# A change to a kernel

A Trainium2 kernel in Tile. Each change is traced through the code before it is run; then its result is given, and at the end why.

## The inputs

From the reference program:

~~~python
D_MODEL = 1024
BATCH = 1
SEQ = 128
DEPTH = 2
DEC_BATCH = 1
DEC_SEQ = 1024
PAST_LEN = 256
GRID_W = 64
N_EVEN = (DEPTH + 1) // 2
N_ODD = DEPTH // 2
HALF = D_MODEL // 2
S5_P = 16
S5_G = HALF // S5_P
S5_N = 64
S5_DT_MIN = 0.001
S5_DT_MAX = 0.1
DA_DK = 64
DA_DV = 2 * DA_DK
DA_HEADS = HALF // DA_DV
ROPE_THETA = 10000.0
ROPE_F = DA_DK // 4
Q_BLOCK = 128
SC_WIDTH = 3
LRU_WIDTH = HALF
LRU_BLOCKS = 8
LRU_BS = LRU_WIDTH // LRU_BLOCKS
LRU_CONV = 4
LRU_C = 8.0
D_FF = 2816
FFN_CONV = 3
AB_IN = 4 * HALF
CD_IN = 3 * HALF + 2 * LRU_WIDTH
EPS = 1e-6
kernel_name = "hybrid_s5_diffattn_shortconv_rglru_dit_step"
~~~

The reference program's inputs, by name, type and shape:

~~~text
x_prompt: float32 [1, 128, 1024]
x_sample: float32 [1, 1024, 1024]
cache_attn_k: float32 [1, 1, 256, 4, 2, 64]
cache_attn_v: float32 [1, 1, 256, 4, 128]
state_s5: float32 [1, 1, 2, 2, 32, 64]
state_rglru: float32 [1, 1, 2, 512]
c: float32 [1, 1024]
c_ctx: float32 [1024]
w_mod: float32 [2, 1024, 6144]
b_mod: float32 [2, 6144]
norm_g: float32 [2, 4, 1024]
w_in_ab: float32 [1, 1024, 2048]
w_out_ab: float32 [1, 1024, 1024]
s5_lam_re: float32 [1, 2, 32, 64]
s5_lam_im: float32 [1, 2, 32, 64]
s5_log_dt: float32 [1, 2, 32]
s5_b: float32 [1, 2, 2, 32, 64, 16]
s5_c: float32 [1, 2, 2, 32, 16, 64]
s5_d: float32 [1, 512]
s5_w_glu: float32 [1, 512, 512]
s5_b_glu: float32 [1, 512]
da_lam: float32 [1, 4, 64]
da_g: float32 [1, 128]
w_in_cd: float32 [1, 1024, 2560]
w_out_cd: float32 [1, 1024, 1024]
sc_conv_w: float32 [1, 3, 512]
lru_conv_w: float32 [1, 4, 512]
lru_conv_b: float32 [1, 512]
lru_w_a: float32 [1, 2, 8, 64, 64]
lru_b_a: float32 [1, 2, 512]
lru_w_x: float32 [1, 2, 8, 64, 64]
lru_b_x: float32 [1, 2, 512]
lru_lam: float32 [1, 2, 512]
ffn_w_up: float32 [2, 1024, 5632]
ffn_conv_w: float32 [2, 3, 5632]
ffn_conv_b: float32 [2, 5632]
ffn_w_down: float32 [2, 2816, 1024]
~~~

## The kernel

This version passes the check below. Parts that the changes do not touch are left out, as marked.

~~~python
import itertools
import math
from contextlib import ExitStack
import numpy as np
import concourse.bass as bass
import concourse.tile as tile
from concourse import mybir
F32 = mybir.dt.float32
F32R = mybir.dt.float32r
AF = mybir.ActivationFunctionType
OP = mybir.AluOpType
AX = mybir.AxisListType
PSUM = bass.MemoryType.PSUM
DRAM = bass.MemoryType.DRAM
T = 1152
TS = 1024
NT = 9
D = 1024
NFB = 22
# ... lines 20 to 27 left out
class Whole:
    def __init__(self, hh, hl):
        self.h = hh, hl
    def put(self, k, t, q, ps, sc, sh):
        nc = k.nc
        h = k.cv.tile([128, 4, 128], F32, tag="cv", name=k.nm("h"))
# ... lines 34 to 39 left out
class Blocks:
# ... lines 41 to 48 left out
    def put(self, k, t, q, ps, sc, sh):
        nc = k.nc
        V, G, A = nc.vector, nc.gpsimd, nc.scalar
# ... lines 52 to 58 left out
        if t * 128 + 128 > HT and q:
            cs = slice(max(t * 128 - HT, 0), t * 128 + 128 - HT)
            R = lambda x: self.raw[x][:, :, cs]
            t1, t2 = (k.cv.tile([128, 4, 128], F32, tag="cv", name=k.nm("t"))[:, :, :cs.stop - cs.start] for _ in range(2))
# ... lines 63 to 67 left out
    def rest(self, k):
        nc = k.nc
        V, G, A = nc.vector, nc.gpsimd, nc.scalar
        new = lambda n, tag=None: (k.big if tag else k.big2).tile([128, 4, HT], F32R, tag=tag or "big2", name=k.nm(n))
# ... lines 72 to 81 left out
        temp = lambda: [t[:, i] for t in [k.mid.tile([128, 2, HT], F32, tag="cc", bufs=4, name=k.nm("tf")) for _ in range(2)] for i in range(2)]
# ... lines 83 to 122 left out
class K:
    def __init__(self, tc, a, o, ctx):
        self.tc, self.nc, self.a, self.o = tc, tc.nc, a, o
        self.P = lambda name, bufs, **kw: tc.tile_pool(name=name, bufs=bufs, **({} if kw.get("space") == DRAM else {"reuse_waits": "tile"}), **kw)
        self.dram = {}
        self.lastw, self.wdma = None, []
        P = lambda name, bufs, **kw: ctx.enter_context(self.P(name, bufs, **kw))
# ... lines 130 to 132 left out
    def nm(self, s="t"):
        self._n += 1
        return f"{s}_{self._n}"
# ... lines 136 to 144 left out
    def mm3(self, ps, xs, ys, first=True, last=True):
        nc = self.nc
        n = len(xs)
        for i in range(n):
            (xh, xl), (yh, yl) = xs[i], ys[i]
            for j, (x, y) in enumerate(((xh, yh), (xh, yl), (xl, yh))):
                nc.tensor.matmul(ps, x, y, start=first and i == 0 and j == 0, stop=last and i == n - 1 and j == 2)
# ... lines 152 to 161 left out
    def split_w(self, src, shape, eng=None):
        raw = self.wr.tile(shape, F32, tag="wr", name=self.nm("wr"))
# ... lines 164 to 167 left out
        self.wdma.append(i)
# ... lines 169 to 208 left out
        bufs = {"bufs": 2} if tag == "V" else {}
# ... lines 210 to 230 left out
    def mod_pe(self, l, js, psp, rowp, tag, cols=None):
        nc, a = self.nc, self.a
        for j in js:
            for h in range(2):
                ps = psp.tile([2, 512], F32, tag="ps", name=self.nm("mps"))
                for q in range(4):
                    wt = self.wr.tile([128, 2, 512], F32, tag="wr", name=self.nm("wm"))
                    nc.sync.dma_start(wt, a["w_mod"][l, q * 256:(q + 1) * 256, j * D + h * 512:j * D + h * 512 + 512]
                                      .rearrange("(k p) c -> p k c", p=128))
                    for i in range(2):
                        k = q * 2 + i
                        nc.tensor.matmul(ps, self.sil[:, k:16:8], wt[:, i], start=k == 0, stop=k == 7)
# ... lines 243 to 245 left out
    def mod_cols(self, l, js, pool, ptag, psp, tag, bufs):
        nc = self.nc
        out = []
        for j in js:
# ... lines 250 to 255 left out
            out.append(c)
        return out
    def mod_dve(self, l, j, h0, w, pool, psp, pstag, rowp, tag):
        nc, a = self.nc, self.a
        acc = [pool.tile([128, w], F32, tag="macc", bufs=2, name=self.nm("macc")) for _ in range(2)]
        for k in range(8):
            wt = pool.tile([128, w], F32, tag="mw", bufs=3, name=self.nm("mw"))
            nc.sync.dma_start(wt, a["w_mod"][l, k * 128:(k + 1) * 128, j * D + h0:j * D + h0 + w])
            for v in range(2):
                s = self.sil[:, v * 8 + k:v * 8 + k + 1]
                if k == 0:
                    nc.vector.tensor_scalar(acc[v], wt, s, None, op0=OP.mult)
                else:
                    nc.vector.scalar_tensor_tensor(acc[v], wt, s, acc[v], op0=OP.mult, op1=OP.add)
# ... lines 270 to 302 left out
    def pre(self, t, x, tmp, cols, H):
# ... lines 304 to 307 left out
        for q in range(2):
# ... lines 309 to 312 left out
            H.put(self, t, q, ps, sc, sh)
# ... lines 314 to 503 left out
    def s5_prep(self, b, psp):
# ... lines 505 to 508 left out
        Q = lambda tag, shape: self.SP.tile(list(shape), F32, tag=tag, bufs={"et": 2, "b": 5, "d": 4}[tag], name=self.nm(tag))
# ... lines 510 to 580 left out
        W = self.SC.tile([128, G_, 2, 128], F32, tag="W", bufs=2, name=self.nm("W"))
# ... lines 582 to 591 left out
    def s5_main(self, b, tabs, psp):
# ... lines 593 to 599 left out
        lo, up = slice(64, 128), slice(0, 64)
# ... lines 601 to 620 left out
        for r, xi in ((1, x[2]), (0, x[0])):
            V.tensor_tensor(xi[up, :, 0], xi[up, :, 0], self.rin[up, r, g0:g0 + G_], op=OP.add)
            V.tensor_tensor(xi[lo, :, 127], xi[lo, :, 127], self.rin[lo, r, g0:g0 + G_], op=OP.add)
            X = S([128, 578], "X")
            V.tensor_tensor_scan(X[up, 2:578], fl(R)[up], fl(xi)[up], 0.0, op0=OP.mult, op1=OP.add)
            V.tensor_tensor_scan(X[lo, 0:576][:, ::-1], fl(R)[lo][:, ::-1], fl(xi)[lo][:, ::-1], 0.0,
                                 op0=OP.mult, op1=OP.add)
            G.tensor_copy(self.fs[up, r, g0:g0 + G_], X[up, 145:145 + 144 * 3 + 1:144])
            G.tensor_copy(self.fs[lo, r, g0:g0 + G_], X[lo, 128:128 + 144 * 3 + 1:144])
            w = X[:, 1:577].rearrange("q (g c) -> q g c", c=144)
            G.tensor_copy(w[up, :, 0], self.ini[up, r, g0:g0 + G_])
            G.memset(w[up, :, 128:129], 0.0)
            G.tensor_copy(w[lo, :, 127], self.ini[lo, r, g0:g0 + G_])
            G.memset(w[lo, :, 143:144], 0.0)
            v.append(w)
        v1, v0 = v
        y = []
        for e0, e1, op in ((E[0], E[1], OP.subtract), (E[1], E[0], OP.add)):
# ... lines 639 to 642 left out
            y.append(y0)
# ... lines 644 to 675 left out
    def glu(self, gp, pin):
# ... lines 677 to 684 left out
        def load(i):
            if i < 16:
                q, k = blocks[i]
                y = tile("y", NY)
                nc.sync.dma_start(y.rearrange("p (j c) -> p j c", j=8), ys[k, :, :, q * 36:q * 36 + 36])
                Y[i] = y.rearrange("p (j c) -> p c j", j=8)
# ... lines 691 to 695 left out
        def raw(i):
            if i < 8:
                r = tile("s", NS)[:, :256]
                nc.sync.dma_start(r, a["s5_w_glu"][0, i % 4 * 128:i % 4 * 128 + 128, i // 4 * 256:i // 4 * 256 + 256])
                raws.append(r)
# ... lines 701 to 706 left out
        for i in range(4):
            W.append([gp.tile([128, 512], F32R, tag="w", bufs=8, name=self.nm("gw")) for _ in "hl"])
        for i in range(NS):
            raw(i)
        for i in range(NY):
            load(i)
# ... lines 713 to 727 left out
        for q in range(4):
            for m in range(4):
# ... lines 730 to 741 left out
                self.sigs.append(pin(nc.scalar.activation(sg, ps, AF.Sigmoid, bias=bg[:, m:m + 1])))
                pin(nc.vector.tensor_tensor(v(sg), Y[q * 4 + m], v(sg), op=OP.mult))
                load(q * 4 + m + NY)
# ... lines 745 to 773 left out
    def phase_a(self):
        nc, a = self.nc, self.a
        with ExitStack() as ctx:
            P = lambda name, bufs, **kw: ctx.enter_context(self.P(name, bufs, **kw))
            self.small = P("smalla", 4)
            big = P("biga", 2)
            self.wr = P("wr", 4)
# ... lines 781 to 786 left out
            with ExitStack() as tctx:
                PT = lambda name, bufs, **kw: tctx.enter_context(self.P(name, bufs, **kw))
# ... lines 789 to 799 left out
            QT = self.QT
            w = a["w_in_ab"][0]
            def block(b):
                us = self.scratch(f"us{b}", [128, 8, 144])
                uj = QT.tile([128, 8, 144], F32, tag="Q", name=self.nm("uj"))
                W = self.wcol(w, b * 128)
# ... lines 806 to 814 left out
            with ExitStack() as tctx:
                PT = lambda name, bufs, **kw: tctx.enter_context(self.P(name, bufs, **kw))
# ... lines 817 to 823 left out
                for b in range(8):
                    if b < 7:
                        tabs[b + 1] = self.s5_prep(b + 1, psp)
                    with self.tc.high_priority(offset=80):
# ... lines 828 to 841 left out
    def ctx_kv(self, psp):
        nc, a = self.nc, self.a
        QT = self.QT
# ... lines 845 to 856 left out
        cv = QT.tile([128, 2, 512], F32, tag="Q", name="cv")
        nc.sync.dma_start(cv, a["cache_attn_v"][0, 0].rearrange("(b t) h e -> t b (h e)", t=128))
        ch = QT.tile([128, 2, 512], F32, tag="Q", name="cvh")
        nc.scalar.activation(ch.bitcast(F32R), cv, AF.Copy)
        nc.vector.tensor_tensor(cv, cv, ch, op=OP.subtract)
        for x, y in ((0, ch), (1, cv)):
            nc.sync.dma_start(vh[x, 0:256].rearrange("(b t) e -> t b e", t=128), y)
    def qkv_v(self, hh, hl, psp):
        nc, a = self.nc, self.a
        QT = self.QT
        w = a["w_in_ab"][0]
        vh = self.scratch("vh", [2, self.KS, 512])
        for q in range(2):
            c0 = 1536 + q * 256
            cs = slice(q * 256, q * 256 + 256)
            W = [self.split_w(w[k * 512:(k + 1) * 512, c0:c0 + 256].rearrange("(k p) c -> p k c", p=128), [128, 4, 256])
# ... lines 873 to 887 left out
    def qkv_qk(self, hh, hl, psp, fill):
        nc, a = self.nc, self.a
        QT = self.QT
# ... lines 891 to 895 left out
        for h in range(4):
            for nme, off in (("k", 1024), ("q", 512)):
                W = self.wcol(w, off + h * 128)
# ... lines 899 to 941 left out
    def attn(self):
# ... lines 943 to 945 left out
        with ExitStack() as ctx:
            P = lambda name, bufs, **kw: ctx.enter_context(self.P(name, bufs, **kw))
# ... lines 948 to 952 left out
            wt = P("wt", 3)
            hctx = [ctx.enter_context(ExitStack()) for _ in range(3)]
            SP = lambda i, name, bufs, **kw: hctx[i].enter_context(self.P(name, bufs, **kw))
# ... lines 956 to 985 left out
            for h in range(4):
                for i in range(8):
                    units.append((h, i * 128, 0, 1280, i // 2, i % 2))
                units.append((h, TS, 1280, 128, 4, 0))
            heads, us = {}, []
            for t in units:
# ... lines 992 to 994 left out
                us.append(u)
# ... lines 996 to 998 left out
            def S(u, m):
                A = u.A[m] = psA.tile([128, 1536], F32, tag="A", name=self.nm("sA"))
# ... lines 1001 to 1021 left out
            def T_(u, b):
                if b == 0:
                    u.w = us[us.index(u) - 1].w if u.i else [wt.tile([128, 10, 256], F32R, tag=f"w{x}", name=self.nm("w" + x)) for x in "hl"]
# ... lines 1025 to 1035 left out
            def H(u, b, act):
# ... lines 1037 to 1059 left out
            def V(u):
# ... lines 1061 to 1066 left out
                done.append(u)
# ... lines 1068 to 1088 left out
                if pu:
                    todo.append((pu, of[:, w:w + 2]))
# ... lines 1091 to 1131 left out
            for k in range(N + 3):
# ... lines 1133 to 1136 left out
                if us[k + 1:] and us[k + 1].h == 2 and us[k + 1].c == 4:
                    hctx[1].close()
                    self.mctx = self.late.enter_context(ExitStack())
                    glu = self.glu(self.mctx.enter_context(self.P("gp", 1, side="right")), pin)
                    next(glu)
                if k == N - 1:
                    hctx[2].close()
                    hctx[0].close()
                    wo = self.mctx.enter_context(self.P("wo", 7, side="right"))
# ... lines 1146 to 1148 left out
                    self.psG = self.mctx.enter_context(self.P("psG", 4, space=PSUM, side="right"))
# ... lines 1150 to 1152 left out
                do(H, k - 2, 8, False)
                do(C, k, 1)
                do(H, k - 2, 0, False)
# ... lines 1156 to 1162 left out
                do(H, k - 2, 4, True)
# ... lines 1164 to 1174 left out
                if u and (u.i or u.c == 4):
                    vs.append(V(u))
# ... lines 1177 to 1182 left out
    def rows_cols(self, srcs, psp, tag, out):
# ... lines 1184 to 1188 left out
        for b in range(0, len(rows), 128):
            m = min(128, len(rows) - b)
            r = self.mid.tile([128, 128], F32, tag="mid", name=self.nm("rows"))
# ... lines 1192 to 1211 left out
    def out_split(self, raws, W, sigs=None):
        nc = self.nc
        C = self.C1.tile([128, 8, D], F32R, tag="C1", name=self.nm("Wo"))
# ... lines 1215 to 1227 left out
    def mixer_out(self, l, W, xin, xout, H, keep={}):
# ... lines 1229 to 1232 left out
        for t in range(NT):
# ... lines 1234 to 1237 left out
            yr = self.mid.tile([128, 8, 128], F32, tag="mid", name=self.nm("yr"))
# ... lines 1239 to 1242 left out
            x = self.mid.tile([128, D], F32, tag="mid", name=self.nm("x"))
# ... lines 1244 to 1246 left out
            yh, yl = (self.mid.tile([128, 8, 128], F32R, tag="mid", name=self.nm(n)) for n in ("yh", "yl"))
# ... lines 1248 to 1254 left out
            for ks in groups:
                for h in range(2):
                    sl = slice(h * 512, h * 512 + 512)
                    self.mm3(ps[h], [(yh[:, k], yl[:, k]) for k in ks], [[x[:, sl] for x in W[k]] for k in ks],
                             first=ks[0] == 0, last=ks[-1] == 7)
# ... lines 1260 to 1262 left out
            self.pre(t, x, tmp, cols, H)
    def mod_piece(self, l, j, h0, w=256):
        self.mod_dve(l, j, h0, w, self.mp, self.pt, "pt", self.rp, "r")
    def ffn(self, l, hh, hl, acc, back):
        nc = self.nc
        w_up, w_down = self.a["ffn_w_up"][l], self.a["ffn_w_down"][l]
        cst = self.cvc[l]
        pend = []
        for fb in range(NFB):
            mh = self.mid.tile([128, T], F32R, tag="mid", name=self.nm("mh"))
            ml = self.mid.tile([128, T], F32R, tag="mid", name=self.nm("ml"))
            W = [self.wcol(w_up, b * 128) for b in (fb, NFB + fb)]
            for c, (i0, i1, o0, o1) in enumerate(CHF):
                no = o1 - o0
                g = []
                for s in range(2):
                    b = fb + s * NFB
                    cw = [cst[:, j * 44 + b:j * 44 + b + 1] for j in range(4)]
                    cc = self.cv.tile([128, 386], F32, tag="cv", name=self.nm("cc"))
                    def use(ps, i0_, i1_):
                        q = o0 - i0
                        nc.scalar.activation(cc[:, :no], ps[:, q:q + no], AF.Identity, bias=cw[3], scale=cw[1])
                        def tap(oa, ob, j, d):
                            nc.vector.scalar_tensor_tensor(
                                cc[:, oa - o0:ob - o0], ps[:, oa + d - i0:ob + d - i0], cw[j],
                                cc[:, oa - o0:ob - o0], op0=OP.mult, op1=OP.add)
                        if c == 0:
                            tap(1, 385, 0, -1)
                            tap(0, 385, 2, 1)
                        elif c == 1:
                            tap(385, 769, 0, -1)
                            tap(385, 769, 2, 1)
                        else:
                            tap(769, 1024, 0, -1)
                            tap(1025, 1152, 0, -1)
                            tap(769, 1023, 2, 1)
                            tap(1024, 1151, 2, 1)
                        if s == 0:
                            nc.scalar.activation(cc[:, :no], cc[:, :no], AF.Gelu_apprx_tanh)
                    self.proj(W[s], hh, hl, self.ps, "ps", ((i0, i1),), use)
                    g.append(cc)
                nc.vector.tensor_tensor(g[1][:, :no], g[0][:, :no], g[1][:, :no], op=OP.mult)
                nc.scalar.activation(mh[:, o0:o1], g[1][:, :no], AF.Copy)
                nc.vector.tensor_tensor(ml[:, o0:o1], g[1][:, :no], f(mh[:, o0:o1]), op=OP.subtract)
            pend.append((mh, ml, fb))
            if back:
                self.mod_piece(*back.pop(0))
            if fb == NFB - 3:
                self.down(pend[:1], acc, w_down)
                pend = pend[1:]
            elif fb % 2 == 0 and 2 <= fb < NFB - 3:
                self.down(pend[:2], acc, w_down)
                pend = pend[2:]
            if back:
                self.mod_piece(*back.pop(0))
        self.down(pend, acc, w_down)
    def down(self, grp, acc, w_down):
        nc = self.nc
        W = [self.split_w(w_down[fb * 128:(fb + 1) * 128, :], [128, D], nc.gpsimd) for _, _, fb in grp]
        for t in range(NT):
            ts = slice(t * 128, t * 128 + 128)
            for h in range(2):
                ps = self.pd.tile([128, 512], F32, tag="pd", name=self.nm("dps"))
                sl = slice(h * 512, h * 512 + 512)
                self.mm3(ps, [(mh[:, ts], ml[:, ts]) for mh, ml, _ in grp], [(wh[:, sl], wl[:, sl]) for wh, wl in W])
                if grp[0][2] == 0:
                    nc.vector.tensor_copy(acc[t][:, sl], ps)
                else:
                    nc.vector.tensor_tensor(acc[t][:, sl], acc[t][:, sl], ps, op=OP.add)
    def ffn_end(self, acc, xin, ga, xout, cols, H):
        nc = self.nc
        for t in range(NT):
            p, g = (self.wr, "wr") if t % 2 else (self.nrm, "n")
            x = p.tile([128, D], F32, tag=g, name=self.nm("x"))
            nc.sync.dma_start(x, xin[t * 128:t * 128 + 128])
            y = acc[t]
            rs = self.rstd(self.sumsq([y], self.junk), D)
            g = ga[t == 8]
            for i, p in enumerate(g):
                sl = slice(i * D // len(g), (i + 1) * D // len(g))
                nc.vector.scalar_tensor_tensor(y[:, sl], y[:, sl], rs, p, op0=OP.mult, op1=OP.mult)
            nc.vector.tensor_tensor(y, y, x, op=OP.add)
            nc.sync.dma_start(xout[t * 128:t * 128 + 128], y)
            self.pre(t, y, x, cols, H)
    def pair(self, raw, eng, pool, tag, bufs=None):
        p = pool.tile([128, 2] + list(raw.shape)[1:], F32R, tag=tag, name=self.nm("wp"), **({"bufs": bufs} if bufs else {}))
# ... lines 1349 to 1367 stand in the diff
        def split(n, i):
            u = fbs[n]
            if i == 0:
                u.s = wt("s", "s", 1)
# ... lines 1372 to 1378 stand in the diff
                tt(G, w["S4"], w["12"], w["S2"], OP.subtract)
                tt(G, w["S3"], w["11"], w["21"], OP.subtract)
        def prod(n, i):
            u = fbs[n]
            x = PRODS[i][1]
            ps = u.bank[i] = self.bank2("sps")
            y = H[x]
            steps = [(u.p[i][:, w, k], y[j][:, k]) for k in range(4) for w, j in ((0, 0), (0, 1), (1, 0))]
            for m, (w, z) in enumerate(steps):
                for c in range(2):
                    nc.tensor.matmul(ps[:, c, :W2], w, z[:, c * W2:c * W2 + W2], start=m == 0, stop=m == len(steps) - 1)
        def evict(n, i):
            u = fbs[n]
            ps = u.bank[i][:, :, :W2]
            new = lambda tag, m: self.mid.tile([128, 2, HT], F32, tag=tag, bufs=2, name=self.nm(m))
            if i == 1:
                X, U = new("xu", "X"), new("xu", "U")
                u.x, u.y, u.u2, u.u3 = two(X[:, 0]), two(X[:, 1]), two(U[:, 0]), two(U[:, 1])
                A.activation(u.y, ps, AF.Copy)
            elif i == 2:
                A.activation(u.x, ps, AF.Copy)
                tt(V, u.u2, u.x, u.bank[0][:, :, :W2], OP.add)
                u.C = [new("C", "C")]
                u.c11, u.c12 = two(u.C[0][:, 0]), two(u.C[0][:, 1])
                tt(G, u.c12, u.u2, u.y, OP.add)
            elif i == 3:
                tt(V, u.c12, u.c12, ps, OP.add)
            elif i == 4:
                tt(V, u.c11, u.x, ps, OP.add)
            elif i == 5:
                tt(V, u.u3, u.u2, ps, OP.add)
                u.C.append(new("C", "C"))
                tt(G, two(u.C[1][:, 1]), u.u3, u.y, OP.add)
            elif i == 6:
                tt(V, two(u.C[1][:, 0]), u.u3, ps, OP.add)
        order = [(0, i) for i in range(6)]
        for n in range(1, NFB):
            order += [(n, 0), (n - 1, 6)] + [(n, i) for i in range(1, 6)]
# ... lines 1417 to 1427 stand in the diff
                split(*order[m + 2])
            prod(n, i)
            if m == 0:
                H.rest(self)
            if i == 5:
                rests.append(self.up_rest(l, n, fbs[n].C))
            if rests and next(rests[0], 1):
                rests.pop(0)
            evict(n, i)
            if i == 6 and n + 2 < NFB:
                load(n + 2)
            if m == len(order) - 2:
                early()
        for r in rests:
            for _ in r:
                pass
    def up_rest(self, l, fb, C):
        nc = self.nc
        cst = self.cvc[l]
        g = []
        def row(s):
            b = fb + s * NFB
            cw = [cst[:, j * 44 + b:j * 44 + b + 1] for j in range(4)]
            src = C[s].rearrange("p n c -> p (n c)")
            cc = self.mid.tile([128, T], F32, tag="cc", bufs=4, name=self.nm("cc"))
            g.append(cc)
            nc.scalar.activation(cc, src, AF.Identity, bias=cw[3], scale=cw[1])
            yield
            for j, d in ((0, -1), (2, 1)):
                for s0, s1 in ((0, TS), (TS, T)):
                    o0, o1 = s0 + max(0, -d), s1 - max(0, d)
                    nc.vector.scalar_tensor_tensor(cc[:, o0:o1], src[:, o0 + d:o1 + d], cw[j], cc[:, o0:o1], op0=OP.mult, op1=OP.add)
                yield
        yield from row(0)
        nc.scalar.activation(g[0], g[0], AF.Gelu_apprx_tanh)
        yield from row(1)
        h, m = g
        nc.vector.tensor_tensor(m, h, m, op=OP.mult)
        (nc.gpsimd if fb == NFB - 1 else nc.sync).dma_start(self.scratch(f"m{l}", [NFB, 128, T])[fb], m)
        yield
    GROUPS = (range(0, 8), range(8, 15), range(15, 22))
    def down_w(self, l, fb):
        nc = self.nc
        raw = self.wrd.tile([128, D], F32, tag="wr", name=self.nm("wr"))
        nc.sync.dma_start(raw, self.a["ffn_w_down"][l, fb * 128:fb * 128 + 128])
        pool, tag = (self.wd0, "wd0") if fb < 4 or 15 <= fb < 19 else (self.wd1, "wd1")
        self.Wd[fb] = self.pair(raw, nc.gpsimd if fb % 2 else nc.vector, pool, tag)
    def down_rows(self, l, gi, t):
        fbs = self.GROUPS[gi]
        r = self.wrd.tile([128, len(fbs), 128], F32, tag="wr", name=self.nm("mr"))
        self.nc.sync.dma_start(r, self.scratch(f"m{l}", [NFB, 128, T])[fbs[0]:fbs[-1] + 1, :, t * 128:t * 128 + 128].rearrange("f p t -> p f t"))
        return r
    def down2(self, l, rows, finish):
        nc = self.nc
        W, acc = self.Wd, []
        todo = list(range(8, NFB))
        for fb in range(4, 8):
            self.down_w(l, fb)
        for gi, fbs in enumerate(self.GROUPS):
            n = len(fbs)
            for ts in ((0, 1),) + tuple((t,) for t in range(2, NT)) if gi == 0 else tuple((t,) for t in range(NT)):
                mts = [self.pair(rows.pop((gi, t)) if (gi, t) in rows else self.down_rows(l, gi, t), nc.vector, self.dm, "dm") for t in ts]
                pss = [self.bank2("dps") for _ in ts]
                for i, fb in enumerate(fbs):
                    for ps, mt in zip(pss, mts):
                        for j, (x, y) in enumerate(((0, 0), (1, 0), (0, 1))):
                            for h in range(2):
                                nc.tensor.matmul(ps[:, h], mt[:, x, i], W[fb][:, y, h * 512:h * 512 + 512],
                                                 start=i == 0 and j == 0, stop=i == n - 1 and j == 2)
                for t, ps in zip(ts, pss):
                    pv = ps.rearrange("p h c -> p (h c)")
                    if gi == 0:
                        acc.append(self.acc.tile([128, D], F32, tag="acc", name=self.nm("acc")))
                        nc.scalar.activation(acc[t], pv, AF.Copy)
                    else:
                        nc.vector.tensor_tensor(acc[t], acc[t], pv, op=OP.add)
                    if todo and todo[0] < self.GROUPS[min(gi + 1, 2)][-1] + 1:
                        self.down_w(l, todo.pop(0))
                    if gi == 2:
                        finish(t, acc[t], pv)
    def bank2(self, name):
        return self.ps.tile([128, 2, 512], F32, tag="ps", name=self.nm(name))
    def ffn_fin(self, t, y, junk, xin, ga, out):
        nc = self.nc
        x = self.wrd.tile([128, D], F32, tag="wr", name=self.nm("x"))
# ... lines 1513 to 1535 left out
    def mixer1(self, hh, hl):
        nc, a = self.nc, self.a
        V, A = nc.vector, nc.scalar
# ... lines 1539 to 1543 left out
        M = lambda dt=F32, n="t": self.mid.tile([128, T], dt, tag="mid", name=self.nm(n))
# ... lines 1545 to 1552 left out
        def P(c0, use):
            self.proj(self.wcol(w, c0), hh, hl, self.ps, "ps", CH, use)
# ... lines 1555 to 1564 left out
        def lru_branch(j):
            L = self.C1.tile([128, 6, T], F32, tag="C1", name=self.nm("L"))
# ... lines 1567 to 1577 left out
            for d in range(2):
# ... lines 1579 to 1584 left out
                t = A.activation(t_, r, AF.Tanh, scale=self.hc[:, d * 4 + j:d * 4 + j + 1])
                if j < 3:
                    self.behind(t, s)
                A.activation(r, r, AF.Exp, scale=self.nc8[:, d * 4 + j:d * 4 + j + 1])
                V.scalar_tensor_tensor(m_, r, 1.0, t_, op0=OP.add, op1=OP.mult)
                i = A.activation(t_, t_, AF.Sqrt)
                if d == 0:
                    self.behind(A.activation(self.junk[:, 0:1], self.ones, AF.Sigmoid), i)
                V.scalar_tensor_tensor(t_, r, 1.0, t_, op0=OP.add, op1=OP.mult)
                V.tensor_scalar(r, m_, -1.0, 1.0, op0=OP.mult, op1=OP.add)
                nc.gpsimd.tensor_tensor(i_, i_, xc, op=OP.mult)
                V.tensor_tensor(i_, i_, t_, op=OP.mult)
                h0 = self.h1c[:, d * 4 + j:d * 4 + j + 1]
                c0 = 0 if d == 0 else TS - 1
                c1 = TS if d == 0 else T - 1
                V.scalar_tensor_tensor(i_[:, c0:c0 + 1], r[:, c0:c0 + 1], h0, i_[:, c0:c0 + 1], op0=OP.mult, op1=OP.add)
                V.memset(r[:, c0:c0 + 1], 0.0)
                V.memset(r[:, c1:c1 + 1], 0.0)
                hd = tm[4] if d == 0 else m_
                if d == 0:
                    V.tensor_tensor_scan(hd, r, i_, 0.0, op0=OP.mult, op1=OP.add)
                    V.tensor_copy(self.lfin[:, j:j + 1], hd[:, T - 1:T])
                else:
                    V.tensor_tensor_scan(hd[:, ::-1], r[:, ::-1], i_[:, ::-1], 0.0, op0=OP.mult, op1=OP.add)
                    V.tensor_copy(self.lfin[:, 4 + j:5 + j], hd[:, TS:TS + 1])
                hsd.append(hd)
            g = M()
            P(2048 + j * 128, lambda ps, i0, i1: A.activation(g[:, i0:i1], ps, AF.Gelu_apprx_tanh))
            nc.gpsimd.tensor_tensor(hsd[0], hsd[0], hsd[1], op=OP.add)
            V.tensor_tensor(g, hsd[0], g, op=OP.mult)
            emit(4 + j, g)
        for j in range(4):
            lru_branch(j)
            conv_branch(j)
        ps = self.pt.tile([128, 512], F32, tag="pt", name="lfps")
        nc.tensor.transpose(ps[0:8, 0:128], self.lfin, self.id)
        ft = self.junk[:8, :128]
        V.tensor_copy(ft, ps[0:8, 0:128])
        nc.gpsimd.dma_start(self.o["o_lru"][0, 0].rearrange("d (j p) -> (d j) p", p=128), ft)
        return {k: keep[k] for k in list(keep)[-2:]}
    def lru_consts(self):
        nc, a = self.nc, self.a
        self.lruc = self.const([128, 64], "lruc")
        v = lambda x: x.rearrange("a b -> (a b)")
        self.rows_cols([(v(a["lru_lam"][0]), 8), (v(a["lru_b_a"][0]), 8), (v(a["lru_b_x"][0]), 8), (v(a["sc_conv_w"][0]), 12),
                        (v(a["lru_conv_w"][0]), 16), (a["lru_conv_b"][0], 4), (v(a["state_rglru"][0, 0]), 8)],
                       self.pt, "pt", self.lruc)
        self.h1c = self.lruc[:, 56:64]
        c8 = self.softplus_c(self.lruc[:, 0:8])
        self.hc, self.nc8 = self.const([128, 8], "hc"), self.const([128, 8], "nc8")
        self.ts(c8, 0.5, out=self.hc)
        self.ts(c8, -1.0, out=self.nc8)
        self.lfin = self.const([128, 8], "lfin")
    def gate_w(self, j):
        nc, a = self.nc, self.a
        raw = self.wr.tile([128, 4, 128], F32, tag="wr", name=self.nm("lwr"))
        nc.gpsimd.memset(raw, 0.0)
        for d in range(2):
            for s, nme in enumerate(("lru_w_a", "lru_w_x")):
                for q in range(2):
                    nc.scalar.dma_start(raw[q * 64:q * 64 + 64, d * 2 + s, q * 64:q * 64 + 64], a[nme][0, d, j * 2 + q])
        return self.split(raw, [128, 4, 128])
    def phase_c(self, late):
        nc, a = self.nc, self.a
        with ExitStack() as ctx:
            P = lambda name, bufs, **kw: ctx.enter_context(self.P(name, bufs, **kw))
            self.cst = P("cst2", 1)
            self.small = P("smallc", 4)
            with ExitStack() as rctx:
                with ExitStack() as lctx:
                    rows = self.layers(late, lctx, rctx)
                P = lambda name, bufs, **kw: rctx.enter_context(self.P(name, bufs, **kw))
                self.wd1, self.acc = P("wd1", 11), P("acc", 9)
                self.ps = P("psd", 4, space=PSUM)
                ga = []
                def finish(t, y, junk):
                    if t == 0:
                        ga.extend(self.table(self.wrd, "wr", 1, 5, v) for v in range(2))
                    self.ffn_fin(t, y, junk, self.x3[t * 128:t * 128 + 128], ga[t == 8],
                                 self.o["o_ys"][0, t * 128:t * 128 + 128] if t < 8 else self.o["o_yp"][0])
# ... lines 1665 to 1673 stand in the diff
            for _ in self.out_split(raws, W, lambda n: self.sigs[n]):
                next(glu, None)
            for _ in glu:
                pass
            self.mctx.close()
            self.late.close()
            hctx = ctx.enter_context(ExitStack())
            PR = lambda name, bufs: hctx.enter_context(self.P(name, bufs, side="right"))
            self.A, self.B = PR("A", 1), PR("B", 1)
            self.ps = P("ps", 4, space=PSUM)
            self.pd = P("pd", 2, space=PSUM)
            self.pt = P("pt", 2, space=PSUM)
            self.ST, self.STt, self.STn = self.mid, "mid", T
            x1, x2, x3 = (self.scratch(n, [T, D]) for n in ("x1", "x2", "x3"))
            self.x3 = x3
            H = lambda: (self.A.tile([128, 8, T], F32R, tag="A", name=self.nm("hh")),
                         self.B.tile([128, 8, T], F32R, tag="B", name=self.nm("hl")))
            def ACC():
                a8 = self.C1.tile([128, 8, D], F32, tag="C1", name=self.nm("acc"))
                a1 = self.C2.tile([128, D], F32, tag="C2", name=self.nm("acc"))
                return [a8[:, t] for t in range(8)] + [a1]
            c0 = P("c0", 1)
            self.sel = []
            for v in range(2):
                s = c0.tile([128, 128], F32R, name=f"sel{v}")
                nc.vector.memset(f(s), 0.0)
                nc.vector.memset(f(s[:, v:v + 1]), 1.0)
                self.sel.append(s)
            self.cvc = [p.tile([128, 176], F32, name=f"cvc{l}") for l, p in enumerate((c0, self.cst))]
            for l in range(2):
                cw = a["ffn_conv_w"][l].rearrange("j c -> (j c)")
                self.rows_cols([(cw, 132), (a["ffn_conv_b"][l], 44)], self.pt, "pt", self.cvc[l])
            self.junk = None
            hh, hl = H()
            with self.P("rsb", 1) as self.rsb:
                self.mixer_out(0, W, self.xsrc, x1, Whole(hh, hl))
            acc = ACC()
            back = [(0, 5, h) for h in range(0, D, 256)] + [(1, j, h) for j in (1, 0, 2, 4, 3, 5) for h in range(0, D, 256)]
            with self.P("mp", 1) as self.mp, self.P("rp", 2) as self.rp:
                self.ffn(0, hh, hl, acc, back)
            assert not back
            self.junk = P("junk", 1).tile([128, D], F32, name="junk")
            GA = lambda l: [[self.table(self.whi, "whi", l, 5, 0)], [self.table(self.cv, "cv", l, 5, 1, h, 512) for h in (0, 512)]]
            hh, hl = H()
            ga = GA(0)
            cols = self.mod_cols(1, (1, 0), self.nrm, "n", self.pt, "pt", 2)
            self.ffn_end(acc, x1, ga, x2, cols, Whole(hh, hl))
            self.tpt = None
            self.lru_consts()
            keep = self.mixer1(hh, hl)
            hctx.close()
            bctx = rctx.enter_context(ExitStack())
            self.big = bctx.enter_context(self.P("big", 1, side="right"))
# ... lines 1727 to 1735 stand in the diff
            bctx.close()
            R = lambda name, bufs: rctx.enter_context(self.P(name, bufs, side="right"))
            self.wrd, self.wd0, self.dm = R("wrd", 6), R("wd0", 4), R("dm", 2)
            self.Wd = {}
            for i in range(4):
# ... lines 1741 to 1747 stand in the diff
        with self.P("pts", 1, space=PSUM) as p, self.P("tmp", 1) as tmp:
            self.silu_cols(p, tmp)
        self.phase_a()
        self.late = ExitStack()
        self.phase_c(self.attn())
_INS = ["x_prompt", "x_sample", "cache_attn_k", "cache_attn_v", "state_s5", "state_rglru", "c", "c_ctx", "w_mod", "b_mod",
        "norm_g", "w_in_ab", "w_out_ab", "s5_lam_re", "s5_lam_im", "s5_log_dt", "s5_b", "s5_c", "s5_d", "s5_w_glu",
        "s5_b_glu", "da_lam", "da_g", "w_in_cd", "w_out_cd", "sc_conv_w", "lru_conv_w", "lru_conv_b", "lru_w_a", "lru_b_a",
        "lru_w_x", "lru_b_x", "lru_lam", "ffn_w_up", "ffn_conv_w", "ffn_conv_b", "ffn_w_down"]
_OUTS = {"o_yp": (1, 128, 1024), "o_ys": (1, 1024, 1024), "o_k": (1, 1, 128, 4, 2, 64), "o_v": (1, 1, 128, 4, 128),
         "o_s5": (1, 1, 2, 2, 32, 64), "o_lru": (1, 1, 2, 512)}
def kernel(**inputs):
    import concourse.bacc as _bacc
    from concourse.bass_utils import run_bass_kernel_spmd as _run
    nc = _bacc.Bacc("TRN2", target_bir_lowering=False, num_devices=1)
    arrays = {n: np.ascontiguousarray(inputs[n]) for n in _INS}
    arrays.update(host_constants())
    a = {n: nc.dram_tensor(n, v.shape, mybir.dt.from_np(v.dtype), kind="ExternalInput").ap() for n, v in arrays.items()}
    o = {n: nc.dram_tensor(n, s, F32, kind="ExternalOutput").ap() for n, s in _OUTS.items()}
    with tile.TileContext(nc, schedule_with_timeline_sim=True) as tc:
        with ExitStack() as ctx:
            K(tc, a, o, ctx).program()
    r = _run(nc, [arrays], core_ids=[0])
    return tuple(r.results[0][n] for n in _OUTS)
~~~

## The check

Each version is built for the chip and then run in the instruction-level simulator with its race detector on. The run must end, and the outputs must be finite and agree with the reference within bounds. A version can fail by a data race, a semaphore race, a deadlock, NaN or inf, wrong values, a read of memory that it has not written, or a refusal by the build. The simulator fills memory that was never written with NaN and refuses most reads of bytes that still belong to an earlier tile. Tile gives a tile its slot at its first write; tiles of one tag take their slots in the order in which the code first writes them, while other ready work may be reordered; a deadlock over slots is found when the kernel is built.

## Change 1, to the kernel above

~~~diff
--- before.py
+++ after.py
@@ -1349,19 +1349,26 @@
         self.nc.scalar.activation(p[:, 0], raw, AF.Copy)
         eng.tensor_tensor(p[:, 1], raw, f(p[:, 0]), op=OP.subtract)
         return p
-    def up(self, l, H, early):
+    def up_first(self, l):
+        out = []
+        for b in (NFB, 0):
+            out.append(self.wr.tile([128, 8, 128], F32, tag="wr", name=self.nm("w0")))
+            self.nc.sync.dma_start(out[-1], self.a["ffn_w_up"][l][:, b * 128:b * 128 + 128].rearrange("(k p) c -> p k c", p=128))
+        return out
+    def up(self, l, H, first, early):
         nc = self.nc
         V, G, A = nc.vector, nc.gpsimd, nc.scalar
         w_up = self.a["ffn_w_up"][l]
         tt = lambda e, o, x, y, op: e.tensor_tensor(o, x, y, op=op)
-        wt = lambda n, tag, bufs: self.wr.tile([128, 8, 128], F32, tag=tag, bufs=bufs, name=self.nm("w" + n))
+        wt = lambda n, tag, bufs: self.wu.tile([128, 8, 128], F32, tag=tag, bufs=bufs, name=self.nm("w" + n))
         W2 = HT // 2
         class Fb:
             pass
         fbs = [Fb() for _ in range(NFB)]
+        fbs[0].v, fbs[0].g = first
         def load(n):
             u = fbs[n]
-            u.v, u.g = wt("v", "gv", 4), wt("g", "gv", 4)
+            u.v, u.g = (self.wr.tile([128, 8, 128], F32, tag="wr", name=self.nm("w" + x)) if n % 2 == 0 else wt(x, "gv", 2) for x in "vg")
             for r, b in ((u.v, NFB + n), (u.g, n)):
                 nc.sync.dma_start(r, w_up[:, b * 128:b * 128 + 128].rearrange("(k p) c -> p k c", p=128))
         PRODS = (("S2", "T2", G), ("S1", "T1", V), ("11", "11", V), ("S4", "22", G), ("12", "21", V), ("S3", "T3", V), ("22", "T4", V))
@@ -1372,7 +1379,7 @@
                 w = u.w = {"11": u.g[:, 0:4], "12": u.g[:, 4:8], "21": u.v[:, 0:4], "22": u.v[:, 4:8], "S1": u.s[:, 0:4], "S2": u.s[:, 4:8]}
                 tt(G, w["S1"], w["21"], w["22"], OP.add)
                 tt(G, w["S2"], w["S1"], w["11"], OP.subtract)
-            u.p[i] = self.pair(u.w[PRODS[i][0]], PRODS[i][2], self.wr, "p", 3)
+            u.p[i] = self.pair(u.w[PRODS[i][0]], PRODS[i][2], self.wu, "p", 3)
             if i == 1:
                 w = u.w
                 w["S4"], w["S3"] = w["S2"], w["21"]
@@ -1417,11 +1424,10 @@
         order.append((NFB - 1, 6))
         for u in fbs:
             u.p, u.bank = {}, {}
-        with self.tc.high_priority(offset=1200):
-            load(0)
-            load(1)
+        with self.tc.high_priority(offset=600):
             split(0, 0)
             split(0, 1)
+        load(1)
         rests = []
         for m, (n, i) in enumerate(order):
             if m + 2 < len(order):
@@ -1665,9 +1671,10 @@
                 self.down2(1, rows, finish)
     def layers(self, late, fctx, rctx):
         nc, a = self.nc, self.a
+        self.wr = fctx.enter_context(self.P("wr", 2))
         with ExitStack() as ctx:
             P = lambda name, bufs, **kw: ctx.enter_context(self.P(name, bufs, **kw))
-            self.wr, self.cv, self.w, self.C1 = P("wr", 2), P("cv", 4), P("w", 4), P("C1", 1)
+            self.cv, self.w, self.C1 = P("cv", 4), P("w", 4), P("C1", 1)
             self.mid, self.nrm, self.whi, self.C2 = P("mid", 6), P("nrm", 2), P("whi", 5), P("C2", 1)
             glu, raws = late
             W = {}
@@ -1727,9 +1734,10 @@
             for _ in self.out_split(self.out_raw(a["w_out_cd"][0], range(8), [(self.nrm, "n", D)] * 2 + [(self.cv, "cv", 512)] * 2 + [(self.C2, "C2", D), (self.wr, "wr", D)] + [(self.nrm, "n", D)] * 2, self.wdma[-3]), W):
                 pass
             H = Blocks(self)
+            first = self.up_first(1)
             self.mixer_out(1, W, lambda t: x2[t * 128:t * 128 + 128], x3, H, keep)
         P = lambda name, bufs, **kw: fctx.enter_context(self.P(name, bufs, **kw))
-        self.wr, self.mid, self.big2 = P("wru", 1), P("midu", 1), P("big2", 7)
+        self.wu, self.mid, self.big2 = P("wru", 1), P("midu", 1), P("big2", 7)
         self.ps = P("psu", 4, space=PSUM)
         rows = {}
         def early():
@@ -1741,7 +1749,7 @@
                 self.down_w(1, i)
                 if i < 2:
                     rows[0, i] = self.down_rows(1, 0, i)
-        self.up(1, H, early)
+        self.up(1, H, first, early)
         return rows
     def program(self):
         self.setup()
~~~

### Trace

**Step 1. The diff, hunk by hunk.**
- Hunk 1 adds `up_first`: two `[128, 8, 128]` F32 tiles of tag `wr`, filled on the sync queue for blocks `NFB` and `0`. `up` gains `first`, `wt` moves to `self.wu`, and `fbs[0].v, fbs[0].g = first`. `load(n)` takes tag `wr` for even n and tag `gv` (now 2 slots, was 4) for odd n.
- Hunk 2 moves the tag `p` pairs to `self.wu`.
- Hunk 3 drops `load(0)`, lowers the priority offset from 1200 to 600, and moves `load(1)` after the two splits.
- Hunk 4 opens `wr` in `fctx` instead of in `ctx`.
- Hunk 5 calls `up_first(1)` before the second `mixer_out`, and names pool `wru` `self.wu`.
- Hunk 6 passes `first` to `up`.

**Step 2. Do the new tiles hold the right blocks, in the right shape?** The old `load(0)` filled `u.v` from block `NFB + 0 = 22` and `u.g` from block 0. `for b in (NFB, 0)` makes out[0] block 22 and out[1] block 0, so `v, g = first` matches. The columns are 2816..2943 and 0..127, and `w_up` has 2·2816 = 5632 columns. The rearrange is the same, giving `[128, 8, 128]`. Each DMA writes all 1024 elements of a partition, so `u.g[:, 4:8]` and `u.v[:, 4:8]` are initialised before `split(0, 0)` and `split(0, 1)` read them. In `load`, `for x in "vg"` yields exactly two tiles, in the order v, g.

**Step 3. Is the pool stack still last-in first-out?** The left side holds `cst2`, `smallc`, then `wr` (fctx), then `cv`, `w`, `C1` and the rest (ctx). The `with ExitStack() as ctx` block ends before `wru`, `midu` and `big2` are opened in `fctx`. At the end of `lctx` they close as `psu`, `big2`, `midu`, `wru`, `wr`. `wd1` and `acc` open after that. `big`, `wrd`, `wd0` and `dm` are on the right side, a separate order. `wr` was the first pool of `ctx` and is now the first of `fctx`, with nothing opened between, so its place is unchanged. The order holds.

**Step 4. Space.** Inside `ctx` the same pools are live as before. In the up phase the old `wru` had gv 4, s 1 and p 3. A gv or s slot is 8·128·4 = 4096 bytes, and a p slot is 2·4·128·4 = 4096 bytes, so it took 32768 bytes. The new one has gv 2, s 1 and p 3 = 24576 bytes, plus the surviving `wr` with 2 slots. The printed `wr` tiles are at most 4096 bytes each (`[128, D]` and `[128, 8, 128]`), so `wr` is 8192 and the sum is 32768 again. No growth.

**Step 5. Can the two `wr` slots be had when `up_first` writes?** The last earlier user on the printed path is the `(self.wr, "wr", D)` entry handed to `out_raw`, which is one tile. The `for _ in self.out_split(...)` loop is exhausted before `up_first(1)`, so the raw tile's readers are traced earlier and its release does not depend on anything later. One slot waits for that split, and the other for an older `gate_w` or `split_w` raw tile. Both waits point backwards.

**Step 6. Would `mixer_out` want a `wr` slot while both are held?** This is the dangerous case. v0 and g0 are freed only after block 0's splits, and those write tiles of `wu`, whose bytes lie over pools that `mixer_out` uses. A third `wr` tile requested inside `mixer_out(1, ...)` would therefore close a cycle. The printed requests there are `yr = self.mid.tile`, `x = self.mid.tile` and `yh, yl = (self.mid.tile(...))`. `Blocks.put` takes `k.cv.tile`. Lines 1229 to 1232, 1234 to 1237, 1239 to 1242 and 1260 to 1262 are left out, among them the origin of `tmp`, `cols` and any gate table. No printed line of the path takes `wr`; `ffn_end`, which does, runs before `up_first`. On the printed lines there is no cycle, and some risk stays with the unseen ones.

**Step 7. Does anything read the list of weight DMAs?** `self.wdma[-3]` is evaluated in the `out_raw` call before `up_first`. `up_first` does not append to `self.wdma`. Nothing moves there.

**Step 8. Slot rotation in `up`.** `order` is (0,0)..(0,5), (1,0), (0,6), (1,1)..(1,5), (2,0), (1,6), and so on.
- First trip: v0 and g0 are in the two `wr` slots. `load(1)` takes the two gv slots. `split(1, 0)` is called at m = 4, after `load(1)` in the code.
- At m = 7, (0,6) is done and `load(2)` is traced. It asks for both `wr` slots. The last weight read of block 0 is `split(0, 6)`, "22", traced at m = 5, so both release points precede it.
- At (1,6), m = 14, `load(3)` takes the gv slots, whose last read is `split(1, 6)` at m = 12.
- Middle trip, n = 10: `load(12)` reuses the `wr` pair of block 10 after its "22" split.
- Last trip: `load(21)` follows (19,6) and takes gv. At (20,6), n + 2 = 22 is not below `NFB`, so nothing is loaded.

Four slots of one tag alternated in pairs before. Two tags of two give the same pairing, and no DMA waits on later work.

**Step 9. In-place writes.** `w["S4"], w["S3"] = w["S2"], w["21"]` writes S3 into `u.v[:, 0:4]`. For block 0 this is now a `wr` tile. "21" is read earlier, by S1 and by `tt(G, w["S3"], w["11"], w["21"], OP.subtract)`, whose output equals its second input element for element. Product 4 uses "12", and no later product reads "21" as a weight. GpSimd works on SBUF F32 here, as before. The values are intact.

**Step 10. The altered priority block.** `split(0, 0)` and `split(0, 1)` read tiles whose DMAs are traced long before, so raising them cannot pass their data; Tile records read-after-write edges. They need s and two of the three p slots. `wru` bytes now begin after the kept `wr` and overlay `cv` and `w`. The `reuse_waits` setting `"tile"` keeps waits on those older tiles. The users are the mixer's instructions, none of which needs a result of `up`. `load(1)` at ordinary priority is the first writer of gv, and the later gv loads follow it in code.

**Step 11. Who still reads `self.wr` afterwards?** In `up`, `load` for even n does, as intended. `down_w`, `down_rows` and `ffn_fin` use `self.wrd`. The printed part of `Blocks.rest` uses `k.big`, `k.big2` and `k.mid`, and all three names are set before `H.rest(self)` runs at m = 0. Sync DMAs into `wr` in the up phase wait on Tile's semaphores for their readers. The Trainium skill's page "DMA: Bandwidth & Descriptors" says data has landed only at the full increment, and Tile places that wait for the first GpSimd and ScalarE reads.

**Step 12. Weighing.** No fault follows from the printed lines. The riskiest new access is the pair of `wr` tiles held across `mixer_out(1, ...)`. What closes it is that the mixer's printed tiles come from `self.mid` and `k.cv`, together with `self.wr = fctx.enter_context(self.P("wr", 2))`, which keeps the bytes alive past `ctx`. Were it to fail, a slot deadlock at build would come first. The forecast is a pass.

Verdict before the run: it passes the check (chance of passing: 87 in 100).

### Result

The version passed the check.

## Why change 1 passed

A near version deadlocked:

~~~text
DeadlockException: Deadlock detected!
  line 1774, in kernel: with tile.TileContext(nc, schedule_with_timeline_sim=True) as tc:
~~~

From that version to this one:

~~~diff
--- before.py
+++ after.py
@@ -1361,5 +1361,5 @@
         w_up = self.a["ffn_w_up"][l]
         tt = lambda e, o, x, y, op: e.tensor_tensor(o, x, y, op=op)
-        wt = lambda n, tag, bufs: self.wr.tile([128, 8, 128], F32, tag=tag, bufs=bufs, name=self.nm("w" + n))
+        wt = lambda n, tag, bufs: self.wu.tile([128, 8, 128], F32, tag=tag, bufs=bufs, name=self.nm("w" + n))
         W2 = HT // 2
         class Fb:
@@ -1369,5 +1369,5 @@
         def load(n):
             u = fbs[n]
-            u.v, u.g = wt("v", "gv", 4), wt("g", "gv", 4)
+            u.v, u.g = (self.wr.tile([128, 8, 128], F32, tag="wr", name=self.nm("w" + x)) if n % 2 == 0 else wt(x, "gv", 2) for x in "vg")
             for r, b in ((u.v, NFB + n), (u.g, n)):
                 nc.sync.dma_start(r, w_up[:, b * 128:b * 128 + 128].rearrange("(k p) c -> p k c", p=128))
@@ -1380,5 +1380,5 @@
                 tt(G, w["S1"], w["21"], w["22"], OP.add)
                 tt(G, w["S2"], w["S1"], w["11"], OP.subtract)
-            u.p[i] = self.pair(u.w[PRODS[i][0]], PRODS[i][2], self.wr, "p", 3)
+            u.p[i] = self.pair(u.w[PRODS[i][0]], PRODS[i][2], self.wu, "p", 3)
             if i == 1:
                 w = u.w
@@ -1672,7 +1672,8 @@
     def layers(self, late, fctx, rctx):
         nc, a = self.nc, self.a
+        self.wr = fctx.enter_context(self.P("wr", 2))
         with ExitStack() as ctx:
             P = lambda name, bufs, **kw: ctx.enter_context(self.P(name, bufs, **kw))
-            self.wr, self.cv, self.w, self.C1 = P("wr", 2), P("cv", 4), P("w", 4), P("C1", 1)
+            self.cv, self.w, self.C1 = P("cv", 4), P("w", 4), P("C1", 1)
             self.mid, self.nrm, self.whi, self.C2 = P("mid", 6), P("nrm", 2), P("whi", 5), P("C2", 1)
             glu, raws = late
@@ -1737,5 +1738,5 @@
             self.mixer_out(1, W, lambda t: x2[t * 128:t * 128 + 128], x3, H, keep)
         P = lambda name, bufs, **kw: fctx.enter_context(self.P(name, bufs, **kw))
-        self.wr, self.mid, self.big2 = P("wru", 1), P("midu", 1), P("big2", 7)
+        self.wu, self.mid, self.big2 = P("wru", 1), P("midu", 1), P("big2", 7)
         self.ps = P("psu", 4, space=PSUM)
         rows = {}
~~~

The easiest place to break was the life of block 0's raw weights. `up_first(1)` fills two `wr` tiles before `mixer_out`, and `split(0, 0)` reads them only after the `ctx` pools have closed. Here `self.wr = fctx.enter_context(self.P("wr", 2))` stays open, and `wru` opens above it, so the `s` and `p` tiles cannot lie on v0 or g0.

In the near version `wr` was the first pool of `ctx`. It closed, and `wru` opened from the same base over those bytes. It had eight slots of 4096 bytes, and the two held tiles take 8192. A `wru` tile on those bytes must wait until v0 and g0 are released. Their release needs block 0's splits, and these write `s` and `p` tiles of that same pool. `load(1)`'s `gv` tiles may also lie there, but the splits also need `s` and `p`. If `s` or an early `p` tile lands on v0 or g0, the reader waits for its own source's release.

The message says only `Deadlock detected!` for the `TileContext`, so the exact tile pair is likely, not shown. The deciding rule follows from the code's pool order and the check's rule that a tile takes its slot at its first write. That deadlock yields no program.

On a chip. No chip run of this version is shown, and a pass in the simulator leaves that open.

The trace in hindsight. Step 12 decided it: it names `self.wr = fctx.enter_context(self.P("wr", 2))` as what keeps the bytes alive past `ctx`, and steps 3, 4 and 10 place `wru` after it. The trace never spelled out the overlay of `s` or `p` on v0 and g0, and it ranked holding the slots across `mixer_out` first. Recounted: 32768 bytes before, 24576 + 8192 after; `split(1, 0)` at m = 4, `load(2)` at m = 7, `load(3)` at m = 14. Step 6 rested on left-out mixer lines and step 5 partly guessed the older tile's owner; the build's success settles both doubts as to deadlock.

To carry over. When a tile is filled in one pool scope and read after that scope closes, check that the pool outlives the last reader, and that no pool opened over its bytes holds a tile which that reader must write.
